# A change to a kernel

A Trainium2 kernel in Tile for eight cores. Each change is traced through the code before it is run; then its result is given, and at the end why.

## The inputs

From the reference program:

~~~python
D_MODEL = 1024
BATCH = 1
SEQ = 1024
DEPTH = 2
ALPHA = (2 * DEPTH) ** 0.25
BETA = (8 * DEPTH) ** -0.25
N_EVEN = (DEPTH + 1) // 2
N_ODD = DEPTH // 2
CHUNK = 128
A_WIDTH = D_MODEL // 2
A_GROUPS = 4
A_GROUP_DIM = A_WIDTH // A_GROUPS
B_HEADS = 8
B_KV_HEADS = 2
B_HEAD_DIM = (D_MODEL // 2) // B_HEADS
CMP_STRIDE = 16
CMP_BLOCK = 2 * CMP_STRIDE
SEL_BLOCK = 64
N_SELECT = 16
WINDOW = 512
Q_BLOCK = 128
N_BUCKETS = 32
MAX_DISTANCE = 1024
CONV_WIDTH = 31
FFN_HIDDEN = ((8 * D_MODEL // 3 + 255) // 256) * 256
PROJ_WIDTH = 2 * A_WIDTH + B_HEADS * B_HEAD_DIM + 6 * B_KV_HEADS * B_HEAD_DIM + 3 * B_HEADS
NEG_INF = -1e30
FORCE = 1e9
kernel_name = "hybrid_gmlp_nsa_conformer_deepnorm"
~~~

The reference program's inputs, by name, type and shape, before any split over the cores:

~~~text
x: bfloat16 [1, 1024, 1024]
rel_bias: bfloat16 [32, 8]
hyb_w_in: bfloat16 [1, 1024, 2328]
hyb_w_out: bfloat16 [1, 1024, 1024]
gmlp_ln_g: bfloat16 [1, 512]
gmlp_ln_b: bfloat16 [1, 512]
gmlp_w_s: bfloat16 [1, 4, 128, 128]
gmlp_b_s: bfloat16 [1, 4, 128]
cmp_pe_k: bfloat16 [1, 32, 64]
cmp_w1_k: bfloat16 [1, 2048, 64]
cmp_w2_k: bfloat16 [1, 64, 64]
cmp_pe_v: bfloat16 [1, 32, 64]
cmp_w1_v: bfloat16 [1, 2048, 64]
cmp_w2_v: bfloat16 [1, 64, 64]
conv_w_in: bfloat16 [1, 1024, 2048]
conv_b_in: bfloat16 [1, 2048]
conv_dw_w: bfloat16 [1, 31, 1024]
conv_dw_b: bfloat16 [1, 1024]
conv_ln_g: bfloat16 [1, 1024]
conv_ln_b: bfloat16 [1, 1024]
conv_w_out: bfloat16 [1, 1024, 1024]
conv_b_out: bfloat16 [1, 1024]
ffn_w_gate: bfloat16 [2, 1024, 2816]
ffn_w_up: bfloat16 [2, 1024, 2816]
ffn_w_down: bfloat16 [2, 2816, 1024]
norm_mix_g: bfloat16 [2, 1024]
norm_mix_b: bfloat16 [2, 1024]
norm_ffn_g: bfloat16 [2, 1024]
norm_ffn_b: bfloat16 [2, 1024]
~~~

## The kernel

This version passes the check below. Parts that the changes do not touch are left out, as marked.

~~~python
import numpy as np
import ml_dtypes
import concourse.bass as bass
import concourse.tile as tile
from concourse import mybir
from concourse.masks import make_identity
AF = mybir.ActivationFunctionType
ALU = mybir.AluOpType
AX = mybir.AxisListType
BF = mybir.dt.bfloat16
F32 = mybir.dt.float32
P = 128
D = 1024
T = 1024
# ... lines 15 to 22 left out
L_S = 1151
L_W = 767
L_C = 2016
OFF_G, OFF_W, OFF_C = 0, L_S, L_S + L_W
L_ALL = 8 * 512
def input_shard_spec():
    return {"rel_bias": (None, ("core_a", "core_b", "hbm"))}
def _one_hot():
    starts = np.array(BUCKET_START)
    oh = np.zeros((33, L_ALL), np.float32)
    def put(off, dists, limit=None):
        for n, d in enumerate(dists):
            if d < 0 or (limit is not None and d >= limit):
                oh[32, off + n] = 1.0
            else:
                oh[np.searchsorted(starts, d, side="right") - 1, off + n] = 1.0
    put(OFF_G, 1023 - np.arange(L_S))
    put(OFF_W, 639 - np.arange(L_W), WIN)
    put(OFF_C, 992 - np.arange(L_C))
    return oh.astype(ml_dtypes.bfloat16)
def kernel(tc, ins, outs):
# ... lines 44 to 48 left out
    x = ins["x"][0]
    w_in = ins["hyb_w_in"][0]
    oh_dram = nc.inline_tensor(_one_hot(), name="bucket_onehot")
    gtab = nc.dram_tensor("gtab", [8, 512], BF)
    const = tc.alloc_tile_pool(name="const", bufs=1)
    ring = tc.alloc_tile_pool(name="ring", bufs=9)
    work = tc.alloc_tile_pool(name="work", bufs=2)
    psA = tc.alloc_tile_pool(name="psA", bufs=4, space=bass.MemoryType.PSUM)
    psT = tc.alloc_tile_pool(name="psT", bufs=2, space=bass.MemoryType.PSUM)
    sync_dep = mybir.DependencyInfo(mybir.DependencyClass.Sync, mybir.DependencyReason.DATA)
    w_dmas, hold = [], []
    def wtile(src, kt, n, depth=3):
        t = ring.tile([P, kt, n], BF, name="wt", tag="wt")
        d = nc.sync.dma_start(t[:], src)
        for h in hold:
            tc.add_manual_dep(d.ins, h.name, sync_dep, reason="leave the queues to the exchange")
        hold.clear()
        if len(w_dmas) >= depth:
            tc.add_manual_dep(d.ins, w_dmas[-depth].ins.name, sync_dep, reason="bounded prefetch depth")
        w_dmas.append(d)
        return t
    ones = const.tile([P, 512], BF, name="ones")
    nc.vector.memset(ones[:], 1.0)
    ident = const.tile([P, P], BF, name="ident")
    make_identity(nc, ident[:])
    ident_a = const.tile([P, P], BF, name="ident_a")
    nc.vector.tensor_scalar(ident_a[:], ident[:], ALPHA, None, ALU.mult)
    flip = const.tile([P, P], BF, name="flip")
    nc.gpsimd.memset(flip[:], 0.0)
    nc.gpsimd.affine_select(out=flip[:], in_=flip[:], pattern=[[1, P]], compare_op=ALU.not_equal, fill=1.0, base=-127,
                            channel_multiplier=1)
    identf = const.tile([P, P], F32, name="identf")
    nc.vector.tensor_copy(identf[:], ident[:])
    mhalf = const.tile([P, 1], F32, name="mhalf")
    nc.gpsimd.memset(mhalf[:], -0.5)
    def rsqrt_to(out, var):
        tmp = work.tile([P, 1], F32, name="rs_tmp")
        nc.vector.tensor_scalar(tmp[:], var, EPS, None, ALU.add)
        nc.gpsimd.tensor_tensor(out, tmp[:], mhalf[:], ALU.pow)
    att = tc.alloc_tile_pool(name="att", bufs=1)
    psS = tc.alloc_tile_pool(name="psS", bufs=2, space=bass.MemoryType.PSUM)
    w_in_k = w_in.rearrange("(k p) n -> p k n", p=P)
    def cols(name, layer, lo, n):
        return ins[name][layer].rearrange("(k p) n -> p k n", p=P)[:, :, lo:lo + n]
    def keep_warm(n):
        ps = psA.tile([P, 512], F32, name="psa", tag="a")
        for _ in range(n):
            nc.tensor.matmul(ps[:], ones[:, 0:P], ones[:], start=True, stop=True)
    xo = att.tile([P, D], BF, name="xo")
    nc.sync.dma_start(xo[:], x[bass.ds(pid * P, P), :])
    w_qkv = [wtile(w_in_k[:, :, 1024:1536], 8, 512)]
    early = tc.alloc_tile_pool(name="early", bufs=1)
    oh = early.tile([33, L_ALL], BF, name="oh")
    nc.sync.dma_start(oh[:], oh_dram[:, :])
    tbl = att.tile([33, 1], BF, name="tbl")
    nc.vector.memset(tbl[32:33, :], MASK)
    nc.sync.dma_start(tbl[0:32, :], ins["rel_bias"][:, :])
    w_qkv += [wtile(w_in_k[:, :, lo:lo + n], 8, n) for lo, n in ((1536, 512), (2048, 280))]
    K_S, K_W, K_C, V_C, Q_, V_S, V_W, G_, BLK = 0, 64, 128, 192, 256, 320, 385, 450, 456
    send = att.tile([P, 8, BLK], BF, name="send")
    rcv = att.tile([P, 8, BLK], BF, name="rcv")
    q_s = att.tile([P, T], BF, name="q_s")
    q_w = att.tile([P, T], BF, name="q_w")
    kcT = att.tile([P, 63], BF, name="kcT")
    v_c = att.tile([63, 65], BF, name="v_c")
    nc.gpsimd.memset(send[:, :, V_S + 64:V_S + 65], 1.0)
    nc.gpsimd.memset(send[:, :, V_W + 64:BLK], 1.0)
    nc.gpsimd.memset(q_s[64:128, :], 0.0)
    nc.gpsimd.memset(q_w[0:64, :], 0.0)
    nc.gpsimd.memset(kcT[64:128, :], 0.0)
    nc.gpsimd.memset(v_c[:, 64:65], 1.0)
    pe = att.tile([32, 2, 64], BF, name="pe")
    nc.gpsimd.dma_start(pe[:, 0, :], ins["cmp_pe_k"][0])
    nc.gpsimd.dma_start(pe[:, 1, :], ins["cmp_pe_v"][0])
    wsn = att.tile([P, 4, P], BF, name="wsn")
    nc.gpsimd.dma_start(wsn[:], ins["gmlp_w_s"][0].rearrange("g t s -> t g s"))
    prm = const.tile([72, P], BF, name="prm")
    rows = {}
    n_rows = 0
    for nm, ap in [("gmlp_b_s", ins["gmlp_b_s"][0])] + [
            (f"{nm}{layer}", ins[nm][layer].rearrange("(k p) -> k p", p=P))
            for nm, layer in (("norm_mix_g", 0), ("norm_mix_b", 0), ("norm_ffn_g", 0), ("norm_ffn_b", 0), ("conv_ln_g", 0),
                              ("conv_ln_b", 0), ("norm_mix_g", 1), ("norm_mix_b", 1))]:
        rows[nm] = n_rows
        nc.gpsimd.dma_start(prm[n_rows:n_rows + ap.shape[0], :], ap)
        n_rows += ap.shape[0]
    dwr = [const.tile([124, P], BF, name=f"dwr{i}") for i in range(2)]
    dw_rows = ins["conv_dw_w"][0].rearrange("t (k p) -> (t k) p", p=P)
    for i in range(2):
        nc.gpsimd.dma_start(dwr[i][:], dw_rows[i * 124:(i + 1) * 124, :])
# ... lines 139 to 144 stand in the diff
            nc.tensor.transpose(pt[:, k, :], src[:, k * P:(k + 1) * P], ident[:])
        return nc.vector.tensor_copy(dst, pt[:, 0:n, :])
    xoT = const.tile([P, 8, P], BF, name="xoT")
    keep_warm(6)
# ... lines 149 to 177 stand in the diff
        cc.wait_inc(recv, inc, acquire=[rcv[:]])
    for b in range(2):
        nc.sync.dma_start(gtab[b * 4:b * 4 + 4, :], gs[b][0:P:32, :])
    w1 = att.tile([P, 32, 64], BF, name="w1")
    nc.sync.dma_start(w1[0:64], ins["cmp_w1_k"][0].rearrange("(l d) o -> d l o", d=64))
    nc.sync.dma_start(w1[64:128], ins["cmp_w1_v"][0].rearrange("(l d) o -> d l o", d=64))
    gflat = gtab[:, :].flatten()
    def toeplitz(off, parts, step, n):
        a = gflat[off:off + n].unsqueeze(0).broadcast_to([parts, n])
        v = [list(p) for p in a.ap]
        v[0] = [step, parts]
# ... lines 189 to 198 stand in the diff
    kv_c = att.tile([P, T + 32], BF, name="kv_c")
    pt = psT.tile([P, 8, P], BF, name="pst", tag="t")
    nc.tensor.transpose(pt[:, 0, 0:n_rows], prm[0:n_rows, :], ident[0:n_rows, 0:n_rows])
    nc.tensor.transpose(pt[:, 1, 0:32], pe[:].rearrange("p a b -> p (a b)"), ident[0:32, 0:32])
    for i in range(2):
        nc.tensor.transpose(pt[:, 2 + i, 0:124], dwr[i][:], ident[0:124, 0:124])
    for g in range(4):
        nc.tensor.transpose(pt[:, 4 + g, :], wsn[:, g, :], ident[:])
    nc.vector.tensor_copy(prmT[:, 0:n_rows], pt[:, 0, 0:n_rows])
    nc.vector.tensor_copy(kv_c[:, T:T + 32], pt[:, 1, 0:32])
    for i in range(2):
# ... lines 210 to 215 stand in the diff
        pt = psT.tile([P, 4, P], BF, name="pst", tag="t")
# ... lines 217 to 228 stand in the diff
            nc.tensor.transpose(pt[:, i, :], rcv[:, 4 * half + i, K_S:K_S + P], ident[:])
        copy(k_T[:, 512 * half:512 * half + 512], pt[:].rearrange("p a b -> p (a b)"))
    w_uv = [None, None]
    w_uv[1] = wtile(w_in_k[:, :, 512:1024], 8, 512)
    w_uv[0] = wtile(w_in_k[:, :, 0:512], 8, 512)
    gln = att.tile([P, 2, 512], BF, name="gln")
    nc.sync.dma_start(gln[:, 0, :], ins["gmlp_ln_g"][0:1, :].broadcast_to([P, 512]))
    nc.sync.dma_start(gln[:, 1, :], ins["gmlp_ln_b"][0:1, :].broadcast_to([P, 512]))
    w_o = [wtile(cols("hyb_w_out", 0, c * 512, 512), 8, 512) for c in range(2)]
    chunks = [(c * 512, min(512, HID - c * 512)) for c in range(6)]
    o_all = const.tile([P, 8, 64], BF, name="o_all")
    early.release()
    prob = tc.alloc_tile_pool(name="prob", bufs=3)
    gate = att.tile([P, 8, 3], F32, name="gate")
    m_all = att.tile([P, 8, 2], F32, name="m_all")
    negm = att.tile([P, 8, 2], F32, name="negm")
    m_c = att.tile([P, 8], F32, name="m_c")
    BR = {"s": (0, q_s, tab_s, V_S), "w": (1, q_w, tab_w, V_W)}
    zs, prs, pTs = {}, {}, {}
    def extent(i, nm):
        lo = 0 if nm == "s" else max(0, i - 4)
        return lo, i + 1 - lo
    def logits(i):
        for nm, (b, qq, tab, _) in BR.items():
            j0, n = extent(i, nm)
            z = prob.tile([P, 8 if nm == "s" else 5, P], F32, name=f"z{nm}", tag=f"z{nm}")
            zf = z[:].rearrange("p a b -> p (a b)")
            off = (7 - i) * P if nm == "s" else (5 - n) * P
            for lo in range(0, n * P, 512):
                w = min(512, n * P - lo)
                ps = psA.tile([P, 512], F32, name="psa", tag="a")
                nc.tensor.matmul(ps[:, 0:w], qq[:, i * P:(i + 1) * P], k_T[:, j0 * P + lo:j0 * P + lo + w], start=True, stop=True)
                nc.vector.tensor_tensor_reduce(zf[:, lo:lo + w], ps[:, 0:w], tab[:, off + lo:off + lo + w], 1.0,
                                               m_all[:, i, b:b + 1] if lo else FLOOR, ALU.add, ALU.max, m_all[:, i, b:b + 1])
            zs[nm, i] = zf[:, 0:n * P]
        nc.vector.tensor_scalar(negm[:, i, :], m_all[:, i, :], -1.0, None, ALU.mult)
    def exponentials(i):
        for nm, (b, _, _, _) in BR.items():
            j0, n = extent(i, nm)
            pq = prob.tile([P, 8 if nm == "s" else 5, P], BF, name=f"p{nm}", tag=f"p{nm}")
            nc.scalar.activation(pq[:].rearrange("p a b -> p (a b)")[:, 0:n * P], zs.pop((nm, i)), AF.Exp, bias=negm[:, i, b:b + 1])
            prs[nm, i] = pq
    def turn(i):
        for nm in BR:
            j0, n = extent(i, nm)
            pt = psS.tile([P, 8, P], BF, name="ptp", tag="s")
            pq = prs.pop((nm, i))
            for j in range(n):
                nc.tensor.transpose(pt[:, j, :], pq[:, j, :], flip[:])
            pT = prob.tile([P, 8 if nm == "s" else 5, P], BF, name=f"t{nm}", tag=f"t{nm}", bufs=2)
            (nc.scalar.copy if nm == "s" else nc.vector.tensor_copy)(pT[:, 0:n, :], pt[:, 0:n, :])
            pTs[nm, i] = pT
    def weigh(i, po):
        for nm, (b, _, _, vo) in BR.items():
            j0, n = extent(i, nm)
            pT = pTs.pop((nm, i))
            for j in range(n):
                nc.tensor.matmul(po[:, i % 2, 1 + b, :], pT[:, j, :], rcv[:, j0 + j, vo:vo + 65], start=(j == 0), stop=(j == n - 1))
    def outputs(i0, po, add):
        for i in (i0, i0 + 1):
            nc.tensor.matmul(po[:, i % 2, 0, :], pcT[:, i, :], v_c[:], start=True, stop=True)
        den = work.tile([P, 2, 3], F32, name="den")
        nc.vector.tensor_scalar(den[:], po[:, :, :, 64], 1e-30, None, ALU.max)
        nc.vector.reciprocal(den[:], den[:])
        nc.vector.tensor_tensor(den[:], den[:], gate[:, i0:i0 + 2, :], ALU.mult)
# ... lines 294 to 300 stand in the diff
        if bias is None:
            nc.scalar.mul(hz[:], src, 0.5)
        else:
            nc.vector.tensor_scalar(hz[:], src, bias, 0.5, ALU.add, ALU.mult)
        nc.gpsimd.tensor_tensor(t[:], hz[:], hz[:], ALU.mult)
        nc.gpsimd.tensor_scalar(t[:], t[:], 4 * 0.044715, 1.0, ALU.mult, ALU.add)
        nc.gpsimd.tensor_tensor(t[:], t[:], hz[:], ALU.mult)
        yield
        nc.scalar.activation(t[:], t[:], AF.Tanh, scale=2 * 0.7978845608028654)
        nc.gpsimd.tensor_tensor(t[:], t[:], hz[:], ALU.mult)
        nc.gpsimd.tensor_tensor(out, t[:], hz[:], ALU.add)
        yield
    uv = [att.tile([P, 512], F32, name=f"uv{c}") for c in range(2)]
    def project_uv(c):
        ps = psT.tile([P, 512], F32, name="psu", tag="t")
        for k in range(8):
# ... lines 317 to 331 stand in the diff
            pr_ = slice(64 * half, 64 * half + 64)
# ... lines 333 to 439 stand in the diff
    psY = tc.alloc_tile_pool(name="psY", bufs=1, space=bass.MemoryType.PSUM)
    lat = tc.alloc_tile_pool(name="lat", bufs=1)
    def new_y():
        return [psY.tile([P, 512], F32, name=f"y{h}", tag=f"y{h}") for h in range(2)]
    def residual(y, xTt):
        for k in range(8):
            nc.tensor.matmul(y[k // 4][:, k % 4 * P:k % 4 * P + P], xTt[:, k, :], ident_a[:], start=(k % 4 == 0), stop=False)
    def ln_stats(y):
        st = work.tile([P, 2, 6], F32, name="st2")
        mv = work.tile([P, 2], F32, name="mv")
        rs = work.tile([P, 1], F32, name="rs")
        for h in range(2):
            nc.vector.bn_stats(st[:, h, :], y[h][:])
        nc.vector.bn_aggr(mv[:], st[:])
        rsqrt_to(rs[:], mv[:, 1:2])
        return mv, rs
    def ln_T(y, g_row, b_row, func=None):
# ... lines 457 to 462 stand in the diff
        nc.scalar.activation(xn[1][:], y[1][:], AF.Identity, bias=nmr[:], scale=rs[:])
        g0, b0 = rows[g_row], rows[b_row]
        for h in range(2):
            pt = psT.tile([P, 4, P], F32, name="ptf", tag="t")
            for k in range(4):
                nc.tensor.transpose(pt[:, k, :], xn[h][:, k * P:(k + 1) * P], identf[:])
            for k in range(4 * h, 4 * h + 4):
                g, b = prmT[:, g0 + k:g0 + k + 1], prmT[:, b0 + k:b0 + k + 1]
                if func is not None and h == 0:
# ... lines 472 to 479 stand in the diff
                nc.scalar.activation(xt[:, 4:8, :], xn[0][:].rearrange("p (k t) -> p k t", t=P), func)
        return xt
    def ffn(xt, layer, y, side=None):
        wd_src = ins["ffn_w_down"][layer].rearrange("(k p) n -> p k n", p=P)
        def down(c, hT, wd, kts):
            last = c == len(chunks) - 1
            for h, q in [(h, q) for h in range(2) for q in range(kts)] if last else [(h, q) for q in range(kts) for h in range(2)]:
                nc.tensor.matmul(y[h][:], hT[:, q, :], wd[:, q, h * 512:(h + 1) * 512],
                                 start=False, stop=(last and q == kts - 1))
# ... lines 489 to 496 stand in the diff
            pg = psA.tile([P, 512], F32, name="psa", tag="a")
            pu = psA.tile([P, 512], F32, name="psa", tag="a")
            for ps, w in ((pg, wg), (pu, wu)):
                for q in range(kts):
                    for k in range(8):
                        nc.tensor.matmul(ps[:, q * P:(q + 1) * P], w[:, k, q * P:(q + 1) * P], xt[:, k, :], start=(k == 0),
                                         stop=(k == 7))
            if c == 0:
                residual(y, xt)
            sg = lat.tile([P, 512], F32, name="sg", tag="sg", bufs=2)
            nc.scalar.activation(sg[:, 0:n], pg[:, 0:n], AF.Silu)
            hT = lat.tile([P, 4, P], BF, name="hT", tag="hT", bufs=2)
            nc.vector.tensor_tensor(hT[:, 0:kts, :], sg[:, 0:n].rearrange("p (q t) -> p q t", t=P),
                                         pu[:, 0:n].rearrange("p (q t) -> p q t", t=P), ALU.mult)
            if side:
                side(c)
            if pend:
                down(*pend)
            pend = (c, hT, wd, kts)
        down(*pend)
    y = new_y()
# ... lines 518 to 534 stand in the diff
                n = min(4, 31 - tp)
                nc.gpsimd.tensor_tensor(diag[ct][:, tp:tp + n, :], ident[:].unsqueeze(1).broadcast_to([P, n, P]),
                                            dwT[:, tp:tp + n, ct:ct + 1].broadcast_to([P, n, P]), ALU.mult)
    y = new_y()
    ffn(x1, 0, y, make_diag)
    x2 = ln_T(y, "norm_ffn_g0", "norm_ffn_b0")
# ... lines 541 to 548 stand in the diff
        pg = psA.tile([P, 4, P], F32, name="psa", tag="a")
        pa = psA.tile([P, 4, P], F32, name="psa", tag="a")
        for ps, w, off in ((pg, w_ci[2 * c], 1024 + c * 512), (pa, w_ci[2 * c + 1], c * 512)):
            for q in range(4):
                nc.tensor.matmul(ps[:, q, :], brow[:, off + q * P:off + q * P + P], ones[:, 0:P], start=True, stop=False)
                for k in range(8):
                    nc.tensor.matmul(ps[:, q, :], w[:, k, q * P:(q + 1) * P], x2[:, k, :], start=False, stop=(k == 7))
        th = lat.tile([P, 4, P], F32, name="th", tag="sg", bufs=2)
        nc.scalar.activation(th[:], pg[:], AF.Tanh, scale=0.5)
        nc.vector.scalar_tensor_tensor(hp[:, c4, 32:160], th[:], 1.0, pa[:], ALU.add, ALU.mult)
        hsend = cv.tile([P, 4, 30], BF, name=f"hsend{c}")
        nc.vector.tensor_copy(hsend[:], hp[:, c4, 130:160])
        halo = cv.tile([P, 9, 4, 30], BF, name=f"halo{c}")
        nc.gpsimd.memset(halo[:, 0], 0.0)
        hflat = halo[:].rearrange("p r k t -> p r (k t)")[:, 1:9, :]
        with tc.collective(replica_groups=groups, shared_outs=[hflat], sems=1) as cc:
            (recv,) = cc.sems
            inc = cc.remote_dma_broadcast_einops(hflat, hsend[:].rearrange("p k t -> p (k t)"), remote_sem=recv,
                                                 repeat="R p f -> S p R f")
# ... lines 568 to 574 stand in the diff
            if tp == taps[0]:
                nc.vector.tensor_scalar(acc[n][:], h_, w_, None, ALU.mult)
            else:
                nc.vector.scalar_tensor_tensor((accb if tp == taps[-1] else acc)[n][:], h_, w_, acc[n][:], ALU.mult, ALU.add)
    for h in range(2):
# ... lines 580 to 590 stand in the diff
    for h in range(2):
        nc.tensor.matmul(y[h][:], ones[:, 0:P], brow[:, 2 * D + h * 512:2 * D + h * 512 + 512], start=False,
                         stop=False)
    for h in range(2):
        for k in range(8):
            nc.tensor.matmul(y[h][:], sT[:, k, :], w_co[h][:, k, :], start=False, stop=(k == 7))
    x3 = ln_T(y, "norm_mix_g1", "norm_mix_b1")
    cv.release()
    fin = tc.alloc_tile_pool(name="fin", bufs=1)
    gbf = fin.tile([P, 2, D], BF, name="gbf")
    y = new_y()
    ffn(x3, 1, y)
    for j, nm in enumerate(("norm_ffn_g", "norm_ffn_b")):
        nc.sync.dma_start(gbf[:, j, :], ins[nm][1:2, :].broadcast_to([P, D]))
    mv, rs = ln_stats(y)
    zf = fin.tile([P, D], F32, name="zf")
    mine = fin.tile([P, D], BF, name="mine")
    every = fin.tile([P, 8, D], BF, name="every")
    for h in range(2):
        hs = slice(h * 512, h * 512 + 512)
        nc.vector.scalar_tensor_tensor(zf[:, hs], y[h][:], mv[:, 0:1], gbf[:, 0, hs], ALU.subtract, ALU.mult)
        nc.vector.scalar_tensor_tensor(mine[:, hs], zf[:, hs], rs[:], gbf[:, 1, hs], ALU.mult, ALU.add)
    with tc.collective(replica_groups=groups, shared_outs=[every[:]], sems=1) as cc:
        (recv,) = cc.sems
        inc = cc.remote_dma_broadcast_einops(every[:], mine[:], remote_sem=recv, repeat="R p f -> S p R f")
        cc.wait_inc(recv, inc, acquire=[every[:]])
    nc.sync.dma_start(outs[0][0].rearrange("(r p) f -> p r f", p=P), every[:])
    order.__exit__(None, None, None)
    for pl in (fin, lat, psY, psT, psA, work, ring, const):
        pl.release()
~~~

## The check

Each version is built for the chip and then run in the instruction-level simulator with its race detector on. The run must end, and the outputs must be finite and agree with the reference within bounds. A version can fail by a data race, a semaphore race, a deadlock, NaN or inf, wrong values, a read of memory that it has not written, or a refusal by the build. The simulator fills memory that was never written with NaN and refuses most reads of bytes that still belong to an earlier tile. Tile gives a tile its slot at its first write; tiles of one tag take their slots in the order in which the code first writes them, while other ready work may be reordered; a deadlock over slots is found when the kernel is built.

## Change 1, to the kernel above

~~~diff
--- before.py
+++ after.py
@@ -139,6 +139,10 @@
     w2 = att.tile([P, 64], BF, name="w2")
     nc.gpsimd.dma_start(w2[0:64, :], ins["cmp_w2_k"][0])
     nc.gpsimd.dma_start(w2[64:128, :], ins["cmp_w2_v"][0])
+    brow = const.tile([P, 4 * D], BF, name="brow")
+    nc.vector.memset(brow[:], 0.0)
+    for nm, o, n in (("conv_b_in", 0, 2 * D), ("conv_b_out", 2 * D, D), ("conv_dw_b", 3 * D, D)):
+        nc.gpsimd.dma_start(brow[0:1, o:o + n], ins[nm][:, :])
     def transpose_into(dst, src, n):
         pt = psT.tile([P, 8, P], BF, name="pst", tag="t")
         for k in range(n):
@@ -149,29 +153,32 @@
     transpose_into(xoT[:], xo, 8)
     keep_warm(4)
     gs = [att.tile([P, 512], BF, name=f"gs{b}") for b in range(2)]
-    for c, n in ((0, 512), (1, 512), (2, 280)):
+    ps = psA.tile([P, 512], F32, name="psa", tag="a")
+    for k in range(8):
+        nc.tensor.matmul(ps[:], xoT[:, k, :], w_qkv[0][:, k, :], start=(k == 0), stop=(k == 7))
+    nc.vector.tensor_scalar(send[:, :, Q_:Q_ + 64], ps[:].rearrange("p (s d) -> p s d", s=8), 0.125, None, ALU.mult)
+    for b in range(2):
         ps = psA.tile([P, 512], F32, name="psa", tag="a")
-        for k in range(8):
-            nc.tensor.matmul(ps[:, 0:n], xoT[:, k, :], w_qkv[c][:, k, :], start=(k == 0), stop=(k == 7))
-        if c == 0:
-            nc.vector.tensor_scalar(send[:, :, Q_:Q_ + 64], ps[:].rearrange("p (s d) -> p s d", s=8), 0.125, None, ALU.mult)
-            for b in range(2):
-                ps = psA.tile([P, 512], F32, name="psa", tag="a")
-                for r in range(4):
-                    cc_ = b * 4 + r
-                    nc.tensor.matmul(ps[32 * r:32 * r + 32, :], tbl[:].broadcast_to([33, 32]), oh[:, cc_ * 512:(cc_ + 1) * 512],
-                                     start=True, stop=True, tile_position=(0, 32 * r))
-                (nc.scalar.copy if b else nc.vector.tensor_copy)(gs[b][:], ps[:])
-        else:
-            for q, off in enumerate((K_C, V_C, K_S, V_S) if c == 1 else (K_W, V_W)):
-                dst = send[:, :, off:off + 64].rearrange("p (g s) d -> p g s d", g=2)
-                src = ps[:, q * P:(q + 1) * P].rearrange("p (g d) -> p g d", g=2).unsqueeze(2).broadcast_to([P, 2, 4, 64])
-                if q % 2:
-                    nc.vector.tensor_copy(dst, src)
-                else:
-                    nc.scalar.copy(dst, src)
-        if c == 2:
-            nc.vector.tensor_copy(send[:, :, G_:G_ + 3], ps[:, 256:280].rearrange("p (s d) -> p s d", s=8))
+        for r in range(4):
+            c = b * 4 + r
+            nc.tensor.matmul(ps[32 * r:32 * r + 32, :], tbl[:].broadcast_to([33, 32]), oh[:, c * 512:(c + 1) * 512], start=True,
+                             stop=True, tile_position=(0, 32 * r))
+        (nc.scalar.copy if b else nc.vector.tensor_copy)(gs[b][:], ps[:])
+    def kv_cols(w, los, width, dests, copy):
+        ps = psA.tile([P, 512], F32, name="psa", tag="a")
+        for j, lo in enumerate(los):
+            for k in range(8):
+                nc.tensor.matmul(ps[:, j * P:j * P + width], xoT[:, k, :], w[:, k, lo:lo + width], start=(k == 0), stop=(k == 7))
+        for j, off in enumerate(dests):
+            last = copy(send[:, :, off:off + 64].rearrange("p (g s) d -> p g s d", g=2),
+                        ps[:, j * P:(j + 1) * P].rearrange("p (g d) -> p g d", g=2).unsqueeze(2).broadcast_to([P, 2, 4, 64]))
+        return ps
+    kv_cols(w_qkv[1], (0, 256), P, (K_C, K_S), nc.scalar.copy)
+    kv_cols(w_qkv[1], (128, 384), P, (V_C, V_S), nc.vector.tensor_copy)
+    kv_cols(w_qkv[2], (0,), P, (K_W,), nc.scalar.copy)
+    ps = kv_cols(w_qkv[2], (128,), 152, (V_W,), nc.vector.tensor_copy)
+    sent = nc.vector.tensor_copy(send[:, :, G_:G_ + 3], ps[:, 128:152].rearrange("p (s d) -> p s d", s=8))
+    hold.append(sent.ins)
     with tc.collective(replica_groups=groups, shared_outs=[rcv[:]], sems=1) as cc:
         (recv,) = cc.sems
         inc = cc.remote_dma_broadcast_einops(rcv[:], send[:], remote_sem=recv, rearrange="R p S f -> S p R f")
@@ -189,10 +196,11 @@
         return bass.AP(tensor=a.tensor, offset=a.offset, ap=v)
     tab_s = att.tile([P, T], BF, name="tab_s")
     tab_w = att.tile([P, 640], BF, name="tab_w")
-    tab_c = att.tile([63, T], BF, name="tab_c")
+    tab_c = att.tile([P, T], BF, name="tab_c")
+    nc.gpsimd.memset(tab_c[64:128, :], 0.0)
     nc.sync.dma_start(tab_s[:], toeplitz(OFF_G, P, 1, T))
     nc.sync.dma_start(tab_w[:], toeplitz(OFF_W, P, 1, 640))
-    nc.sync.dma_start(tab_c[:], toeplitz(OFF_C, 63, 16, T))
+    nc.sync.dma_start(tab_c[0:64, :], toeplitz(OFF_C, 64, 16, T))
     prmT = const.tile([P, 72], F32, name="prmT")
     dwT = const.tile([P, 31, 8], F32, name="dwT")
     wsT = att.tile([P, 4, P], BF, name="wsT")
@@ -210,6 +218,8 @@
         nc.vector.tensor_scalar(dwT[:].rearrange("p t k -> p (t k)")[:, i * 124:(i + 1) * 124], pt[:, 2 + i, 0:124], 0.5, None,
                                 ALU.mult)
     nc.vector.tensor_copy(wsT[:], pt[:, 4:8, :])
+    nc.gpsimd.affine_select(out=wsT[:], in_=wsT[:], pattern=[[0, 4], [1, P]], compare_op=ALU.is_ge, fill=0.0, base=0,
+                            channel_multiplier=-1)
     keep_warm(6)
     k_T = att.tile([P, T], BF, name="k_T")
     def queries(lo):
@@ -217,12 +227,11 @@
         for i in range(4):
             nc.tensor.transpose(pt[0:64, i, :], rcv[:, lo + i, Q_:Q_ + 64], flip[:], tile_position=(0, 0))
         for i in range(4):
-            t_ = nc.tensor.transpose(pt[64:128, i, :], rcv[:, lo + i, Q_:Q_ + 64], flip[:], tile_position=(0, 64))
+            nc.tensor.transpose(pt[64:128, i, :], rcv[:, lo + i, Q_:Q_ + 64], flip[:], tile_position=(0, 64))
         cs = slice(lo * P, lo * P + 512)
         nc.vector.tensor_copy(q_s[0:64, cs], pt[0:64].rearrange("p a b -> p (a b)"))
         nc.scalar.copy(q_w[64:128, cs], pt[64:128].rearrange("p a b -> p (a b)"))
-        return t_
-    hold.append(queries(4).ins)
+    queries(4)
     for half, copy in ((0, nc.vector.tensor_copy), (1, nc.scalar.copy)):
         pt = psT.tile([P, 4, P], BF, name="pst", tag="t")
         for i in range(4):
@@ -294,7 +303,7 @@
         br = work.tile([P, 2, 3, 64], F32, name="br")
         nc.vector.tensor_tensor(br[:], po[:, :, :, 0:64], den[:].unsqueeze(3).broadcast_to([P, 2, 3, 64]), ALU.mult)
         add.tensor_tensor(br[:, :, 0, :], br[:, :, 0, :], br[:, :, 1, :], ALU.add)
-        add.tensor_tensor(o_all[:, i0:i0 + 2, :], br[:, :, 0, :], br[:, :, 2, :], ALU.add)
+        return add.tensor_tensor(o_all[:, i0:i0 + 2, :], br[:, :, 0, :], br[:, :, 2, :], ALU.add)
     def gelu(out, src, n, bias=None):
         hz = work.tile([P, n], F32, name=f"hz_{n}")
         t = work.tile([P, n], F32, name=f"gt_{n}")
@@ -317,15 +326,12 @@
             nc.tensor.matmul(ps[:], xoT[:, k, :], w_uv[c][:, k, :], start=(k == 0), stop=(k == 7))
         return gelu(uv[c][:], ps[:], 512)
     logits(7)
-    nc.scalar.activation(gate[:], rcv[:, :, G_:G_ + 3], AF.Tanh, scale=0.5)
-    nc.vector.tensor_scalar(gate[:], gate[:], 0.5, 0.5, ALU.mult, ALU.add)
     pt = psT.tile([P, 8, P], BF, name="pst", tag="t")
     for i in range(8):
         nc.tensor.transpose(pt[:, i, :], rcv[:, i, K_C:K_C + P], ident[:])
     nc.scalar.copy(kv_c[:, 0:T], pt[:].rearrange("p a b -> p (a b)"))
-    queries(0)
+    logits(6)
     exponentials(7)
-    logits(6)
     ps = psT.tile([P, 512], F32, name="psu", tag="t")
     for l in range(32):
         for half in range(2):
@@ -333,107 +339,106 @@
             nc.tensor.matmul(ps[pr_, 0:65], w1[pr_, l, :], kv_c[pr_, l:l + 1025:16], start=(l == 0), stop=(l == 31),
                              tile_position=(64 * half, 64 * half))
     cb = att.tile([P, 1], F32, name="cb")
-    nc.vector.tensor_copy(cb[:], ps[:, 64:65])
     h1 = att.tile([P, 63], BF, name="h1")
-    act_h1 = gelu(h1[:], ps[:, 0:63], 63, cb[:])
+    pcmp = ps
+    logits(5)
+    exponentials(6)
+    turn(7)
+    nc.vector.tensor_copy(cb[:], pcmp[:, 64:65])
+    act_h1 = gelu(h1[:], pcmp[:, 0:63], 63, cb[:])
     next(act_h1)
+    nc.scalar.activation(gate[:], rcv[:, :, G_:G_ + 3], AF.Tanh, scale=0.5)
+    nc.vector.tensor_scalar(gate[:], gate[:], 0.5, 0.5, ALU.mult, ALU.add)
+    queries(0)
     act_v = project_uv(1)
-    exponentials(6)
     next(act_h1)
     next(act_v)
-    logits(5)
-    turn(7)
+    logits(4)
+    exponentials(5)
+    turn(6)
+    po76 = psT.tile([P, 2, 3, 65], F32, name="po", tag="t")
+    weigh(7, po76)
     ps = psT.tile([P, 512], F32, name="psu", tag="t")
     nc.tensor.matmul(ps[0:64, 0:63], w2[0:64, :], h1[0:64, :], start=True, stop=True)
     ps2 = psA.tile([P, 512], F32, name="psa", tag="a")
     nc.tensor.matmul(ps2[0:63, 0:64], h1[64:128, :], w2[64:128, :], start=True, stop=True)
     nc.vector.tensor_copy(kcT[0:64, :], ps[0:64, 0:63])
     nc.vector.tensor_copy(v_c[:, 0:64], ps2[0:63, 0:64])
-    exponentials(5)
-    next(act_v)
-    logits(4)
-    turn(6)
-    po = psT.tile([P, 2, 3, 65], F32, name="po", tag="t")
-    weigh(7, po)
-    psc = psT.tile([P, 8, 64], F32, name="psu", tag="t")
+    logits(3)
+    exponentials(4)
+    turn(5)
+    weigh(6, po76)
+    psc = psA.tile([P, 8, 64], F32, name="psa", tag="a")
     for i in range(8):
         nc.tensor.matmul(psc[:, i, 0:63], q_s[:, i * P:(i + 1) * P], kcT[:], start=True, stop=False)
-        nc.tensor.matmul(psc[:, i, 0:63], tab_c[:, (7 - i) * P:(8 - i) * P], ident[0:63, 0:63], start=False, stop=True)
+        nc.tensor.matmul(psc[:, i, 0:63], tab_c[:, (7 - i) * P:(8 - i) * P], ident[:, 0:63], start=False, stop=True)
+    next(act_v)
+    act_u = project_uv(0)
+    next(act_u)
+    logits(2)
+    exponentials(3)
+    turn(4)
     nc.vector.tensor_reduce(m_c[:], psc[:, :, 0:63], AX.X, ALU.max)
     nc.vector.tensor_scalar(m_c[:], m_c[:], FLOOR, -1.0, ALU.max, ALU.mult)
     zc = att.tile([P, 8, 63], F32, name="zcmp")
     nc.vector.tensor_tensor(zc[:], psc[:, :, 0:63], m_c[:].unsqueeze(2).broadcast_to([P, 8, 63]), ALU.add)
-    exponentials(4)
-    pc = att.tile([P, 8, 64], BF, name="pc")
-    nc.scalar.activation(pc[:, :, 0:63], zc[:], AF.Exp)
-    logits(3)
-    turn(5)
-    weigh(6, po)
-    pt = psS.tile([P, 8, P], BF, name="ptp", tag="s")
-    for i in range(8):
-        nc.tensor.transpose(pt[0:63, i, :], pc[:, i, 0:63], flip[:])
-    pcT = att.tile([63, 8, P], BF, name="pcT")
-    nc.scalar.copy(pcT[:], pt[0:63])
-    exponentials(3)
+    po54 = psT.tile([P, 2, 3, 65], F32, name="po", tag="t")
+    weigh(5, po54)
     st = work.tile([P, 6], F32, name="st1")
     mv = work.tile([P, 2], F32, name="mv")
     rs = work.tile([P, 1], F32, name="rs")
     nc.vector.bn_stats(st[:], uv[1][:])
     nc.vector.bn_aggr(mv[:], st[:])
     rsqrt_to(rs[:], mv[:, 1:2])
+    logits(1)
+    exponentials(2)
+    turn(3)
+    pc = att.tile([P, 8, 64], BF, name="pc")
+    nc.scalar.activation(pc[:, :, 0:63], zc[:], AF.Exp)
     vf = att.tile([P, 512], F32, name="vf")
     vz = att.tile([P, 512], BF, name="vz")
-    nc.gpsimd.tensor_scalar(vf[:], uv[1][:], mv[:, 0:1], rs[:], ALU.subtract, ALU.mult)
-    nc.gpsimd.affine_select(out=wsT[:], in_=wsT[:], pattern=[[0, 4], [1, P]], compare_op=ALU.is_ge, fill=0.0, base=0,
-                            channel_multiplier=-1)
-    logits(2)
-    turn(4)
-    po2 = psT.tile([P, 2, 3, 65], F32, name="po", tag="t")
-    weigh(5, po2)
-    outputs(6, po, nc.gpsimd)
-    exponentials(2)
+    nc.vector.tensor_scalar(vf[:], uv[1][:], mv[:, 0:1], rs[:], ALU.subtract, ALU.mult)
     nc.gpsimd.tensor_tensor(vf[:], vf[:], gln[:, 0, :], ALU.mult)
     nc.gpsimd.tensor_tensor(vz[:], vf[:], gln[:, 1, :], ALU.add)
-    logits(1)
-    turn(3)
-    weigh(4, po2)
-    outputs(4, po2, nc.gpsimd)
-    exponentials(1)
-    act_u = project_uv(0)
+    weigh(4, po54)
     next(act_u)
     logits(0)
+    exponentials(1)
     turn(2)
-    po = psT.tile([P, 2, 3, 65], F32, name="po", tag="t")
-    weigh(3, po)
+    pt = psS.tile([P, 8, P], BF, name="ptp", tag="s")
+    for i in range(8):
+        nc.tensor.transpose(pt[0:63, i, :], pc[:, i, 0:63], flip[:])
+    pcT = att.tile([63, 8, P], BF, name="pcT")
+    nc.scalar.copy(pcT[:], pt[0:63])
     exponentials(0)
     turn(1)
-    weigh(2, po)
-    outputs(2, po, nc.vector)
-    po2 = psT.tile([P, 2, 3, 65], F32, name="po", tag="t")
+    outputs(6, po76, nc.gpsimd)
+    outputs(4, po54, nc.gpsimd)
+    po32 = psT.tile([P, 2, 3, 65], F32, name="po", tag="t")
+    weigh(3, po32)
     turn(0)
-    weigh(1, po2)
-    weigh(0, po2)
-    outputs(0, po2, nc.vector)
-    next(act_u)
-    brow = const.tile([P, 4 * D], BF, name="brow")
+    weigh(2, po32)
+    outputs(2, po32, nc.vector)
+    ps = psA.tile([P, 512], F32, name="psa", tag="a")
+    for g in range(4):
+        nc.tensor.matmul(ps[:, g * P:(g + 1) * P], wsT[:, g, :], vz[:, g * P:(g + 1) * P], start=True, stop=True)
+    po10 = psT.tile([P, 2, 3, 65], F32, name="po", tag="t")
+    weigh(1, po10)
+    weigh(0, po10)
+    hold.append(outputs(0, po10, nc.vector).ins)
+    cat = att.tile([P, 512], BF, name="cat")
+    r0 = rows["gmlp_b_s"]
+    for g in range(4):
+        gs_ = slice(g * P, (g + 1) * P)
+        nc.vector.scalar_tensor_tensor(cat[:, gs_], ps[:, gs_], prmT[:, r0 + g:r0 + g + 1], uv[0][:, gs_], ALU.add, ALU.mult)
+    keep_warm(6)
+    catT = const.tile([P, 8, P], BF, name="catT")
+    transpose_into(catT[:, 0:4, :], cat, 4)
     b_all = const.tile([P, 8, 64], BF, name="b_all")
     with tc.collective(replica_groups=groups, shared_outs=[b_all[:]], sems=1) as cc:
         (recv,) = cc.sems
         inc = cc.remote_dma_broadcast_einops(b_all[:], o_all[:], remote_sem=recv, rearrange="R p S f -> S p R f")
         cc.wait_inc(recv, inc, acquire=[b_all[:]])
-    nc.gpsimd.memset(brow[:], 0.0)
-    for nm, o, n in (("conv_b_in", 0, 2 * D), ("conv_b_out", 2 * D, D), ("conv_dw_b", 3 * D, D)):
-        nc.gpsimd.dma_start(brow[0:1, o:o + n], ins[nm][:, :])
-    ps = psA.tile([P, 512], F32, name="psa", tag="a")
-    for g in range(4):
-        nc.tensor.matmul(ps[:, g * P:(g + 1) * P], wsT[:, g, :], vz[:, g * P:(g + 1) * P], start=True, stop=True)
-    cat = att.tile([P, 512], BF, name="cat")
-    r0 = rows["gmlp_b_s"]
-    for g in range(4):
-        gs_ = slice(g * P, (g + 1) * P)
-        nc.vector.scalar_tensor_tensor(cat[:, gs_], ps[:, gs_], prmT[:, r0 + g:r0 + g + 1], uv[0][:, gs_], ALU.add, ALU.mult)
-    catT = const.tile([P, 8, P], BF, name="catT")
-    transpose_into(catT[:, 0:4, :], cat, 4)
     prob.release()
     psS.release()
     att.release()
@@ -457,6 +462,7 @@
         mv, rs = ln_stats(y)
         nmr = work.tile([P, 1], F32, name="nmr")
         nc.vector.scalar_tensor_tensor(nmr[:], mv[:, 0:1], -1.0, rs[:], ALU.mult, ALU.mult)
+        keep_warm(8)
         xn = [lat.tile([P, 512], F32, name=f"xn{h}", tag=f"xn{h}") for h in range(2)]
         xt = lat.tile([P, 8, P], BF, name="xt", tag="xt", bufs=2)
         nc.vector.tensor_scalar(xn[0][:], y[0][:], mv[:, 0:1], rs[:], ALU.subtract, ALU.mult)
@@ -472,8 +478,8 @@
                     nc.scalar.activation(xt[:, k, :], pt[:, k % 4, :], func, bias=b, scale=g)
                 elif func is not None:
                     nc.vector.tensor_scalar(xn[0][:, k % 4 * P:k % 4 * P + P], pt[:, k % 4, :], g, b, ALU.mult, ALU.add)
-                elif k % 2 == 0:
-                    nc.vector.tensor_scalar(xt[:, k, :], pt[:, k % 4, :], g, b, ALU.mult, ALU.add)
+                elif h == 0:
+                    nc.vector.scalar_tensor_tensor(xt[:, k, :], pt[:, k % 4, :], g, b.broadcast_to([P, P]), ALU.mult, ALU.add)
                 else:
                     nc.scalar.activation(xt[:, k, :], pt[:, k % 4, :], AF.Identity, bias=b, scale=g)
             if func is not None and h == 1:
@@ -489,8 +495,6 @@
         pend = None
         for c, (lo, n) in enumerate(chunks):
             kts = n // P
-            if c == 1 and layer == 0:
-                hold.append(arrived.ins)
             wg = wtile(cols("ffn_w_gate", layer, lo, n), 8, n)
             wu = wtile(cols("ffn_w_up", layer, lo, n), 8, n)
             wd = wtile(wd_src[:, c * 4:c * 4 + kts, :], kts, D)
@@ -518,17 +522,17 @@
     residual(y, xoT)
     for k0 in (0, 4):
         if k0:
-            arrived = transpose_into(catT[:, 4:8, :], b_all[:].rearrange("p h d -> p (h d)"), 4)
+            transpose_into(catT[:, 4:8, :], b_all[:].rearrange("p h d -> p (h d)"), 4)
         for h in range(2):
             for k in range(k0, k0 + 4):
                 nc.tensor.matmul(y[h][:], catT[:, k, :], w_o[h][:, k, :], start=False, stop=(k == 7))
     x1 = ln_T(y, "norm_mix_g0", "norm_mix_b0")
     cv = tc.alloc_tile_pool(name="cv", bufs=1)
     diag = {ct: cv.tile([P, 31, P], BF, name=f"dg{ct}") for ct in range(1, 8)}
-    dve_diag = [(1, tp) for tp in range(14, 31)] + [(ct, tp) for ct in (2, 3, 4) for tp in range(31)]
+    dve_diag = [(ct, tp) for ct in (1, 2, 3, 4) for tp in range(31)]
     pool_diag = [(ct, tp) for ct in (5, 6, 7) for tp in range(0, 31, 4)]
     def make_diag(c):
-        for ct, tp in dve_diag[19 * c:19 * c + 19]:
+        for ct, tp in dve_diag[21 * c:21 * c + 21]:
             nc.vector.tensor_scalar(diag[ct][:, tp, :], ident[:], dwT[:, tp, ct:ct + 1], None, ALU.mult)
         if c == 0:
             for ct, tp in pool_diag:
@@ -541,8 +545,8 @@
     w_ci = [wtile(cols("conv_w_in", 0, c * 512, 512), 8, 512) for c in (2, 0, 3, 1)]
     w_co = [wtile(cols("conv_w_out", 0, c * 512, 512), 8, 512) for c in range(2)]
     hp = cv.tile([P, 8, 160], BF, name="hp")
-    acc = [cv.tile([P, P], F32, name=f"acc{n}") for n in range(2)]
-    accb = [cv.tile([P, P], BF, name=f"accb{n}") for n in range(2)]
+    acc = [cv.tile([P, P], F32, name=f"acc{n}") for n in range(1)]
+    accb = [cv.tile([P, P], BF, name=f"accb{n}") for n in range(1)]
     yc = new_y()
     for c in range(2):
         c4 = slice(4 * c, 4 * c + 4)
@@ -568,7 +572,7 @@
             cc.wait_inc(recv, inc, acquire=[hflat])
         hc = nc.gpsimd.tensor_copy(hp[:, c4, 2:32], halo[:, bass.ds(pid, 1), :, :].rearrange("p o k t -> p (o k) t"))
     hold.append(hc.ins)
-    shares = [(0, range(0, 31)), (1, range(0, 14))]
+    shares = [(0, range(0, 31))]
     for n, (ct, taps) in enumerate(shares):
         for tp in taps:
             h_, w_ = hp[:, ct, 2 + tp:130 + tp], dwT[:, tp, ct:ct + 1]
@@ -580,11 +584,11 @@
         nc.tensor.matmul(yc[h][:], ones[:, 0:P], brow[:, 3 * D + h * 512:3 * D + h * 512 + 512], start=True,
                          stop=False)
     for ct in (1, 2, 3, 4, 5, 6, 7):
-        for tp in range(14 if ct == 1 else 0, 31):
+        for tp in range(31):
             nc.tensor.matmul(yc[ct // 4][:, ct % 4 * P:ct % 4 * P + P], hp[:, ct, 2 + tp:130 + tp], diag[ct][:, tp, :], start=False,
                              stop=(ct == 7 and tp == 30))
     for n, (ct, _) in enumerate(shares):
-        nc.tensor.matmul(yc[0][:, ct * P:(ct + 1) * P], accb[n][:], ident[:], start=False, stop=(n == 1))
+        nc.tensor.matmul(yc[0][:, ct * P:(ct + 1) * P], accb[n][:], ident[:], start=False, stop=True)
     sT = ln_T(yc, "conv_ln_g0", "conv_ln_b0", AF.Silu)
     y = new_y()
     residual(y, x2)
~~~

### Trace

1. Hunks in order.
- `brow` (const): memset moves to Vector, three GpSimd DMAs, now early.
- QKV projection is split into a Q matmul, two `gs` tiles and four `kv_cols` calls (psA tag "a", `send`). `hold` takes `sent`.
- `tab_c` goes from [63,T] to [P,T]; memset of rows 64-127, DMA of 64 rows.
- `wsT` affine_select is earlier; `queries` returns nothing.
- `outputs` returns its last add.
- The attention schedule is reordered: `po76`, `po54`, `po32`, `po10` on tag "t", `psc` moves to tag "a", `pcmp` is held longer, and `vf` moves to Vector.
- `cat`/`catT` move before the collective; `outputs(0)` goes into `hold`.
- `ln_T`: `keep_warm(8)`, and a `scalar_tensor_tensor` for h==0.
- `arrived` is removed; the `dve_diag` slices become 21; `acc`/`accb` become one each; conv taps run 0..30 for ct 1..7; `stop=True`.

2. `brow`. The Vector memset of all 4096 columns precedes the DMAs to row 0 at 0:2048, 2048:3072 and 3072:4096. Tile tracks the overlap, so each DMA waits for the memset. The readers are in the conv section. The const total is unchanged: the same tile, only written earlier. `early` (`oh`, 8192 B) is now live beside it, but `prob`, which follows `early`, takes 3·(4096+2560+2048+1280)+2·(2048+1280)=36608 B, so the peak is not raised. Closed.

3. `kv_cols` columns. The old mapping over `w_qkv[1]` was K_C, V_C, K_S, V_S at 0, 128, 256, 384. The new calls give (0,256) to (K_C,K_S) and (128,384) to (V_C,V_S). For `w_qkv[2]`, K_W reads 0:128. The last call reads 128:280 into `ps[:, 0:152]`; V_W is 0:128, and gates are `ps[:, 128:152]`, 24 values. All match. Does the second `start=True` in one bank harm the first group? The Trainium skill's PSUM page says `first_mm` clears bits over the bank, not data; group j=0 ends at k=7 before j=1 opens, so no open sum is lost. `send` columns 384 and 449:456 come from the memsets, and 450:453 is overwritten by `sent`, later in code. Closed.

4. `hold.append(sent.ins)` is consumed by the next `wtile`, `w_uv[1]`. `sent` needs only `w_qkv`, whose DMAs are earlier on the sync queue. No cycle. `outputs(0)` is consumed by the first `wg` of `ffn`; nothing `outputs(0)` needs sits behind that DMA. `arrived` loses both its definition and its printed use.

5. `tab_c`. Row r starts at OFF_C+16r, so row 63 covers 1918+1008=2926 to 3949. `L_C`=2016 ends at 3933, so does the last row read unwritten bytes? `gtab` is [8,512], 4096 elements, and both `gs` stores fill all of it; `oh` columns past 3933 are zeros, so those values are 0, finite. Rows 64-127 are zeroed. The matmul `tab_c[:, ...]` against `ident[:, 0:63]` has K=128 on both sides; `ident` rows 63-127 are zero in columns 0:63, so they contribute finite times zero. Closed.

6. `pcmp` and the generators. `logits` and `project_uv` use local `ps`, so `pcmp` names the compression bank. Creating a gelu runs nothing; each needs two `next` calls. `act_h1`: after cb, and after `project_uv(1)`, then `h1` is read. `act_v`: before `logits(4)` and after `psc`, before `bn_stats(uv[1])`. `act_u`: after `project_uv(0)` and after `weigh(4,...)`, before `cat`. All complete. `queries(0)` fills q columns 0:512 before `logits(3)` and `psc` (i=0..7); `logits(7..4)` use only 512:1023.

7. Tag "t", two slots, in write order: K_C transposes, `pcmp`, `queries(0)`, psu (uv1), `po76`, psu (w2·h1), psu (uv0), `po54`, `po32`, `po10`, `transpose_into`. `po76` keeps one slot from `weigh(7)` to `outputs(6)`. Meanwhile the other slot passes w2·h1 (freed by the `kcT` copy), uv0 (freed by the first `next(act_u)`) and `po54`. Between `po54` and `outputs(6)` no further "t" tile is written, since the `pc` transpose uses psS. `po32` waits for `outputs(6)`, `po10` for `outputs(4)`, `transpose_into` for `outputs(2)`. All precede in code.

8. Tag "a", four slots. `psc` is held from after `weigh(6)` to `zc`; `logits(2)` between needs two tiles, one per branch (384 columns each). Three slots remain. `psc` is 8·64·4=2048 B, one bank.

9. Tags `ts`/`tw`, two slots each. `turn(7)`, `turn(6)`, `weigh(7)`, `turn(5)`, `weigh(6)`, `turn(4)`, `weigh(5)`, `turn(3)`, `weigh(4)`, `turn(2)` all find a free slot. But `turn(1)` comes before `weigh(3, po32)`, while slots are held by `turn(3)` and `turn(2)`. Is it a cycle? The copy of `turn(1)` waits for `weigh(3)`; that waits for the `po32` slot; that waits for `outputs(6)`, written after `turn(1)`. On a strict code-order Vector stream the `tw` copy would block the `den` ops of `outputs(6)`, and it would hang.

10. Tile orders only first writes within one tag; other ready work may pass. `outputs(6)` needs `pcT`, `v_c`, `gate`, `po76` and work slots. `pcT` needs the psS tile between `turn(2)` and `turn(1)`, whose slot is freed by the `turn(2)` copies; those need `turn(4)`'s slots, freed by `weigh(4)`, already done. Nothing in that chain needs the `turn(1)` copy. So the order `outputs(6)`, `po32`, `weigh(3)`, `turn(1)` copy exists. Likewise `turn(0)`'s copies wait for `weigh(2)`, which needs `po32` and `turn(2)`'s tiles; `turn(0)`'s psS tiles wait for `turn(1)`'s copies, behind `weigh(3)`. There is no dependency cycle, only delay.

11. Other `prob` tags, three slots. z of `logits(4)` takes z(7)'s, freed by `exponentials(7)`; p(0) takes p(3)'s, freed by `turn(3)`. psS alternates and frees at each copy.

12. PSUM groups in `po`. `weigh(7)`, `weigh(6)`, then `outputs`' `start=True` matmuls share a bank, each group finished before the next opens; same-engine writes keep queue order. `outputs` sees all parts: i%2 for 6,7 / 4,5 / 2,3 / 0,1.

13. `vf` on Vector takes two fp32 [P,1] scalars; the Trainium skill's VectorE page demands one dtype for both, and `mv`, `rs` are F32. The GpSimd multiplies touch SBUF only. `wsT` is masked after its copy and before the gate matmul.

14. `ln_T`. The new op has `pt` (PSUM F32) and `b.broadcast_to([P, P])` (SBUF F32): one PSUM tensor input, within the PSUM page's limit. `keep_warm(8)` takes a psA slot and is never read.

15. Conv. `dve_diag` has 4·31=124 entries; six slices of 21 reach 126, so the last has 19 and all are covered; pool covers 5-7. The loop over ct 1..7, tp 0..30 reads only written diagonals. Channel 0 runs 31 taps into `acc[0]`/`accb[0]`, added to `yc[0][:, 0:128]`. Values agree with the earlier split.

16. Weighing: indices, shapes and data match throughout. The riskiest access is `turn(1)`'s `tw` copy ahead of `weigh(3, po32)`; it closes through `outputs(6, po76, nc.gpsimd)`, which does not depend on it. A deadlock there remains the only residual risk, if the builder held Vector work to code order. The forecast is a pass.

Verdict before the run: it passes the check (chance of passing: 75 in 100).

### Result

The version deadlocked.

~~~text
concourse.bass_interp.DeadlockException: Deadlock detected!
Tile tw_861 (needed by I-862, InstTensorCopy from kernel.py::288) is waiting for a slot of tag 'tw' (without tag= or offset=, a tile's tag is its name) of pool 'prob' (bufs=2); all of that tag's slots are held by tw_791, tw_836.
Tile po_883 (needed by I-884, InstMatmult from kernel.py::295) is waiting for a slot of tag 't' of pool 'psT' (bufs=2); all of that tag's slots are held by po_616, po_746.
Tile ts_856 (needed by I-857, InstTensorCopy from kernel.py::288) is waiting for a slot of tag 'ts' (without tag= or offset=, a tile's tag is its name) of pool 'prob' (bufs=2); all of that tag's slots are held by ts_784, ts_830.
If the tiles on a line above must be live at the same time, raise bufs= for their tag or give some of them another tag.
Core 0, ins I-866, InstTensorScalarPtr from kernel.py::300 deadlocked waiting for instruction I-862, InstTensorCopy from kernel.py::288 to start in instruction I-866
Core 0, ins I-867, InstReciprocal from kernel.py::301 deadlocked waiting for instruction I-866, InstTensorScalarPtr from kernel.py::300 to complete in instruction I-867
Core 0, ins I-868, InstTensorTensor from kernel.py::302 deadlocked waiting for instruction I-867, InstReciprocal from kernel.py::301 to complete in instruction I-868
Core 0, ins I-870, InstTensorTensor from kernel.py::304 deadlocked waiting for instruction I-868, InstTensorTensor from kernel.py::302 to complete in instruction I-870
Core 0, ins I-870, InstTensorTensor from kernel.py::304 deadlocked waiting for instruction I-866, InstTensorScalarPtr from kernel.py::300 to start in instruction I-870
Core 0, ins I-871, InstTensorTensor from kernel.py::305 deadlocked waiting for instruction I-870, InstTensorTensor from kernel.py::304 to complete in instruction I-871
Core 0, ins I-872, InstTensorTensor from kernel.py::306 deadlocked waiting for instruction I-871, InstTensorTensor from kernel.py::305 to complete in instruction I-872
[cut]
~~~

## Trying a fix

Step 9 found this: tw_861 and ts_856 are turn(1)'s, their holders turn(3)'s and turn(2)'s, po_883 is po32. I-866 of outputs(6) awaits the start of I-862, the order step 10 dismissed. The repair puts weigh(3) before turn(1), likewise weigh(2) before turn(0). The message is cut.

~~~diff
--- before.py
+++ after.py
@@ -412,11 +412,11 @@
     nc.scalar.copy(pcT[:], pt[0:63])
     exponentials(0)
-    turn(1)
     outputs(6, po76, nc.gpsimd)
     outputs(4, po54, nc.gpsimd)
     po32 = psT.tile([P, 2, 3, 65], F32, name="po", tag="t")
     weigh(3, po32)
+    turn(1)
+    weigh(2, po32)
     turn(0)
-    weigh(2, po32)
     outputs(2, po32, nc.vector)
     ps = psA.tile([P, 512], F32, name="psa", tag="a")
~~~

outputs(6) now stands ahead of the turn(1) copies, so po76 is released, po32 gets its slot and weigh(3) frees the tiles of turn(3). weigh(2) likewise frees those of turn(2) before turn(0). pcT needs only copies of turn(2), whose slots weigh(4) freed. The order of first writes within each tag is unchanged and no space is added. What remains is a fault later in the change that the deadlock hid, such as in the moved collectives. Chance of passing: 86 in 100.

The patched version passed the check.

The run confirms the cure for the check; the patched version was not run on a chip. The patch gives up the change's placing of the transposes of `turn(1)` and `turn(0)` ahead of `weigh(3, po32)` and `weigh(2, po32)`. No run tested the `turn(0)` move alone, and no ring needed it. The forecast's "pcT needs only copies of turn(2)" is false: `pcT` also needs `pc`, and so `zc` and `psc`.

## Why change 1 failed

The rule that decides, taken from the message, is that an instruction here waits for an earlier one on its engine to start, so a copy blocked on a slot holds back the later work of its engine, independent or not. Before the change `weigh(3, po)` stood ahead of `turn(1)`, and `weigh(2, po)` ahead of `turn(0)`, so two slots were enough.

On a chip. The build stops while the instructions are being ordered, so no program exists and nothing reaches a chip.

The trace in hindsight. Step 9 found the whole ring. Step 10 discarded it with "other ready work may pass" and "Nothing in that chain needs the `turn(1)` copy", assuming that a blocked copy does not hold later Vector work. Data dependence was checked, and the Vector order that step 9 had named was set aside. Step 16 repeats the error when it says that the copy "closes through" `outputs(6, po76, nc.gpsimd)`, although it names the right residual risk. `turn(1)`, `outputs(6, po76, nc.gpsimd)` and `bufs=2` were all printed.

What step 10 says of `turn(0)` is a different case. Its copies stand before `weigh(2, po32)`, but that is TensorE work which needs `po32` and the tiles of `turn(2)`, and it stands behind the transposes of `turn(0)`, not behind a blocked Vector copy. Once the copies of `turn(1)` run, no ring is left there, and the printed part of the message shows none; the patched version reorders it all the same.

Step 2's comparison leaves out the `att` tiles, but `att` is open beside both `early` and `prob`, so its conclusion is not upset. Step 4's "`sent` needs only `w_qkv`" is too narrow: `sent` also needs `xoT`, and so the DMA of `xo`. That DMA stands before the held one as well, so no cycle follows. Steps 7 and 8 hold as slot counts in code order, and step 7's "All precede in code" is true; that `turn(1)` precedes `outputs(6)` as well is taken up only in step 9.

To carry over. When a software-pipelined schedule is reordered, count the live tiles of each tag at every first write in code order, and where a slot's release comes later in the code, look for same-engine work that stands behind the blocked write in the release chain.
